# A change to a kernel

A Trainium2 kernel in raw Bass. Each change is traced through the code before it is run; then its result is given, and at the end why.

## The inputs

From the reference program:

~~~python
D_MODEL = 1024
BATCH = 1
SEQ = 512
DEPTH = 2
DEC_BATCH = 8
DEC_SEQ = 16
PAST_LEN = 512
CHUNK = 64
N_A_LAYERS = max(1, DEPTH // 2)
N_B_LAYERS = DEPTH - N_A_LAYERS
RMS_EPS = 1e-6
FFN_DIM = 2816
FFN_RES = 0.5
MLA_HEADS = 16
MLA_Q_LORA = 384
MLA_KV_LORA = 256
MLA_NOPE = 64
MLA_ROPE = 32
MLA_V = 64
ROPE_BASE = 10000.0
Q_BLOCK = 128
SWA_HEADS = 16
SWA_KV_HEADS = 4
SWA_HEAD_DIM = 64
SWA_REP = SWA_HEADS // SWA_KV_HEADS
WINDOW = 128
WINDOW_CHUNKS = WINDOW // CHUNK
N_BUCKETS = 32
MAX_DISTANCE = 128
NEG_INF = -1e30
kernel_name = "yoco_mla_swa_sink_macaron_step"
~~~

The reference program's inputs, by name, type and shape:

~~~text
x_prompt: float32 [1, 512, 1024]
x_sample: float32 [8, 16, 1024]
cache_mla_latent: float32 [1, 8, 512, 256]
cache_mla_krope: float32 [1, 8, 512, 32]
cache_swa_k: float32 [8, 128, 4, 64]
cache_swa_v: float32 [8, 128, 4, 64]
ffn_norm1: float32 [2, 1024]
ffn1_w_gate: float32 [2, 1024, 2816]
ffn1_w_up: float32 [2, 1024, 2816]
ffn1_w_down: float32 [2, 2816, 1024]
mix_norm: float32 [2, 1024]
ffn_norm2: float32 [2, 1024]
ffn2_w_gate: float32 [2, 1024, 2816]
ffn2_w_up: float32 [2, 1024, 2816]
ffn2_w_down: float32 [2, 2816, 1024]
mla_w_dq: float32 [1, 1024, 384]
mla_q_norm: float32 [1, 384]
mla_w_uq: float32 [1, 384, 1536]
mla_w_dkv: float32 [1, 1024, 288]
mla_kv_norm: float32 [1, 256]
mla_w_uk: float32 [1, 256, 16, 64]
mla_w_uv: float32 [1, 256, 16, 64]
mla_w_o: float32 [1, 1024, 1024]
kv_norm: float32 [1024]
w_kv_shared: float32 [1024, 512]
swa_w_q: float32 [1, 1024, 1024]
swa_sinks: float32 [1, 16]
swa_w_o: float32 [1, 1024, 1024]
rel_bias: float32 [32, 16]
final_norm: float32 [1024]
~~~

## The kernel

This version passes the check below. Parts that the changes do not touch are left out, as marked.

~~~python
import math
from contextlib import ExitStack
import numpy as np
import concourse.bass as bass
from concourse import mybir
F32 = mybir.dt.float32
F32R = mybir.dt.float32r
ALU = mybir.AluOpType
ACT = mybir.ActivationFunctionType
AX = mybir.AxisListType
P = 128
D = 1024
SEQ = 512
NB = 8
SQ = 16
T = SEQ + NB * SQ
PAST = 512
F = 2816
CHUNK = 64
EPS = 1e-6
NH = 16
QL, KL, NOPE, ROPE, VD = 384, 256, 64, 32, 64
KVH, REP, HD = 4, 4, 64
# ... lines 24 to 26 left out
DT = D // P
HT = T // 2
FT = F // P
FFN_LOOPS = (FT - 2) // 4
QKD = NOPE + ROPE
BAND = WIN + CHUNK
LKEYS = PAST + SQ
SKEYS = WIN + SQ
RELS = BAND + CHUNK
# ... lines 36 to 64 left out
N_MLA, N_KV, N_SWA, N_FINAL = 1, 3, 5, 7
ORDER = [(d, h) for h in range(2) for d in range(DT)]
SUM_OF = {0: 0, 1: 1, 2: 2, 3: 3, 4: 3, 5: 4, 6: 5, 7: 6}
ADDS = DT - 1
AHEAD = (0, 2, 6)
OWN_OF = {s: n for n, s in enumerate(AHEAD)}
SQ_BASE = {s: sum(DT if q in AHEAD else 2 * DT for q in range(s) if q != 4) for s in range(8)}
GU = 2 * FT
FFN_OUT = (FT // 2) * 2 * DT
N_OUT = 2 * DT
BIAS_GROUPS = 4
OUT_BASE, _n = {}, BIAS_GROUPS
for _name, _k in (("ffn0", FFN_OUT), ("wo", N_OUT), ("ffn1", FFN_OUT), ("ffn2", FFN_OUT),
                  ("swao", N_OUT), ("ffn3", FFN_OUT), ("end", 0)):
# ... lines 79 to 89 stand in the diff
STG = 3
S_SCALE = QKD ** -0.5
W_SCALE = HD ** -0.5
def at(it, step, value):
    return value if it is None else it * step + value
def half(h):
    return slice(h * HT, (h + 1) * HT)
def lot(i, n):
    return slice(i * n, (i + 1) * n)
def program(nc, a, ctx):
    sb = lambda name, cols, dt=F32: ctx.enter_context(nc.sbuf_tensor(name, [P, cols], dt))
    sem = lambda name: ctx.enter_context(nc.semaphore(name))
# ... lines 102 to 110 left out
    xs = sb("xs", DT * T)
    kvt = sb("kvt", 4 * T)
    spare = sb("spare", 4208)
    split = sb("split", 2 * DT * T, F32R)
    acts = sb("acts", 2 * 4 * T, F32R)
    x = xs[:, :].rearrange("p (d t) -> p d t", t=T)
    kv = kvt[:, :].rearrange("p (m t) -> p m t", t=T)
    sp_hi, sp_lo = (split[:, lot(i, DT * T)].rearrange("p (d t) -> p d t", t=T) for i in range(2))
    act_hi, act_lo = (acts[:, lot(i, 4 * T)].rearrange("p (f t) -> p f t", t=T) for i in range(2))
    rstd, std, acc = (work[:, lot(i, T)] for i in range(3))
    sq = work[:, 1920:3840].rearrange("p (s t) -> p s t", t=HT)
    gt = work[:, 3840:4480].rearrange("p (s t) -> p s t", t=HT)
    ut = work[:, 4480:5120].rearrange("p (s t) -> p s t", t=HT)
    eps, eps_q = consts[:, EPS_COL:EPS_COL + 1], consts[:, EPS_COL + 1:EPS_COL + 2]
    latf = spare[:, 0:2 * T].rearrange("p (m t) -> p m t", t=T)
    krf = spare[0:ROPE, 2 * T:3 * T]
    rope_cos, rope_sin = spare[:, 3 * T:4 * T], spare[:, 4 * T:5 * T]
    r_kv = spare[:, 5 * T:6 * T]
    r_q = acc
    cq = kvt[:, 0:3 * T].rearrange("p (m t) -> p m t", t=T)
# ... lines 131 to 137 stand in the diff
    c_latT = work[:, 0:4 * LKEYS].rearrange("p (s c k) -> p s c k", s=2, c=2)
    c_krT = [work[0:ROPE, 4 * LKEYS:5 * LKEYS], spare[0:ROPE, 3488:3488 + LKEYS]]
    c_lat = work[:, 5 * LKEYS:5 * LKEYS + 2048].rearrange("p (s k c) -> p s k c", s=2, k=4)
    s_p = spare[:, 1920:1920 + 2 * LKEYS].rearrange("p (s k) -> p s k", s=2)
    s_few = [kvt[0:SQ, 2048:2560], spare[0:SQ, 2976:3488]]
    s_pt = xs[:, 4096:5120].rearrange("p (k n) -> p k n", k=4)
    s_stat = spare[:, 4016:4032].rearrange("p (s k) -> p s k", s=2)
    ol_hi = acts[:, 0:4096].rearrange("p (c h t) -> p c h t", c=2, h=NH)
    ol_lo = split[:, 0:DT * T].rearrange("p (d t) -> p d t", t=T)[:, :, 0:SEQ].rearrange("p d (j t) -> p d j t", t=P)
# ... lines 147 to 152 left out
    wq_p = xs[:, 0:4096].rearrange("p (g n r q) -> p g n r q", g=2, n=8, r=REP)
    wq_s = xs[:, 4096:5120].rearrange("p (g b r q) -> p g b r q", g=2, b=NB, r=REP)
# ... lines 155 to 162 left out
    w_vn = spare[0:SQ, 3696:4208]
    psa = ctx.enter_context(nc.psum_tensor("psa", [P, 4, 512], F32))
    psb = ctx.enter_context(nc.psum_tensor("psb", [P, 4, 512], F32))
    consts_in, bias_out, parked, x_back, tables_in, rope_in, ident_in = (sem(s) for s in (
        "consts_in", "bias_out", "parked", "x_back", "tables_in", "rope_in", "ident_in"))
    x_in = [sem(f"x_in{h}") for h in range(2)]
    landed = [sem(f"w_landed{i}") for i in range(RAW_SLOTS)]
    w_hi, w_lo = sem("w_hi"), sem("w_lo")
    n_hi, n_lo, n_sq, n_own, n_sum, n_std, n_rstd, n_gain = (sem(s) for s in (
        "n_hi", "n_lo", "n_sq", "n_own", "n_sum", "n_std", "n_rstd", "n_gain"))
    warmed = sem("warmed")
    n_acc = [sem(f"n_acc{h}") for h in range(2)]
    gu_mm, gate_out, up_out, silu_done, prod_done, act_hid, act_split = (sem(s) for s in (
        "gu_mm", "gate_out", "up_out", "silu_done", "prod_done", "act_hid", "act_split"))
    out_mm, x_upd, stored, kr_stored = (sem(s) for s in ("out_mm", "x_upd", "stored", "kr_stored"))
    y_done = [sem(f"y_done{h}") for h in range(2)]
    proj_mm, proj_out = sem("proj_mm"), sem("proj_out")
    m_sq, m_sum, m_std, m_rstd = (sem(s) for s in ("m_sq", "m_sum", "m_std", "m_rstd"))
# ... lines 181 to 187 stand in the diff
        "s_mm", "s_stats", "s_exp", "s_nrm", "s_tr", "s_ptd", "s_fewd", "s_pv", "s_olat"))
    qk_in, v_in = [sem(f"qk_in{i}") for i in range(2)], [sem(f"v_in{i}") for i in range(2)]
    kr_in = sem("kr_in")
    a_mm, a_stats, a_exp, a_nrm, a_tr, a_ptd, a_pv, a_hid, a_out = (sem(s) for s in (
        "a_mm", "a_stats", "a_exp", "a_nrm", "a_tr", "a_ptd", "a_pv", "a_hid", "a_out"))
    v_tr, v_out, wb_in, wk_in, wk_new = (sem(s) for s in ("v_tr", "v_out", "wb_in", "wk_in", "wk_new"))
    wk_ins = [sem(f"wk_in{i}") for i in range(2)]
    b_hid, b_sink = sem("b_hid"), sem("b_sink")
    b_mm, b_s, b_stats, b_exp, b_nrm, b_tr, b_ptd, b_pv, b_out, b_vn = (sem(s) for s in (
# ... lines 197 to 201 left out
    def tiles(u, first, n=1):
        if first < 16:
            return wa_hi[:, u % 2, first * P:(first + n) * P], wa_lo[:, u % 2, first * P:(first + n) * P]
        return wb_hi[:, u % 4, (first - 16) * P:(first - 16 + n) * P], wb_lo[:, u % 4, (first - 16) * P:(first - 16 + n) * P]
    def used(u, j):
# ... lines 207 to 214 left out
        return proj_mm, PROJ_BASE[name] + PROJ_USED[name][k]
    def load_piece(sp, u, j, it=None):
# ... lines 217 to 220 left out
        src = a["w"][p, :, 0:n] if it is None else a["w"][bass.ds(it * 12 + p, 1), :, :].rearrange("o p n -> p (o n)")
        sp.dma_start(raw[:, (p % RAW_SLOTS) * PIECE:(p % RAW_SLOTS) * PIECE + n], src).then_inc(landed[p % RAW_SLOTS], 16)
    def load_unit(sp, u, it=None):
        for j in range(len(PIECES[u])):
            load_piece(sp, u, j, it)
    def split_hi(act, u, j, it=None):
# ... lines 227 to 239 left out
        nc.scalar.activation(slots(u, j)[0][:, 0:n], raw[:, (p % RAW_SLOTS) * PIECE:(p % RAW_SLOTS) * PIECE + n],
                             ACT.Copy).then_inc(w_hi, 1)
    def split_lo(pool, u, j, it=None):
# ... lines 243 to 245 left out
        hi, lo = slots(u, j)
        nc.gpsimd.tensor_tensor(lo[:, 0:n], raw[:, (p % RAW_SLOTS) * PIECE:(p % RAW_SLOTS) * PIECE + n],
                                hi[:, 0:n].bitcast(F32), ALU.subtract).then_inc(w_lo, 1)
# ... lines 249 to 251 left out
    def split_lo_unit(pool, u, it=None):
        for j in range(len(PIECES[u])):
            split_lo(pool, u, j, it)
    def mm3(ps, w, xx, first, last):
        nc.tensor.matmul(ps, w[0], xx[1], start=first, stop=False)
        nc.tensor.matmul(ps, w[1], xx[0], start=False, stop=False)
        return nc.tensor.matmul(ps, w[0], xx[0], start=False, stop=last)
    def x_ready(eng, s, i):
# ... lines 260 to 264 left out
        elif s in (2, 6):
            if i % DT == 0:
                done = OUT_BASE["wo" if s == 2 else "swao"] + N_OUT - (2 if i == 0 else 0)
                eng.wait_ge(out_mm, done)
                eng.wait_ge(x_upd, done)
        elif s == 4:
            if i == 0:
                eng.wait_ge(proj_mm, PROJ_BASE["kv"] + 8)
# ... lines 273 to 287 left out
    def norm_add(eng, s, i, squares=None):
        d, h = ORDER[i]
        if d:
            eng.wait_ge(*(squares or (n_sq, SQ_BASE[s] + i + 1)))
            done = ADDS * SUM_OF[s] + d - 1
            if done:
                eng.wait_ge(n_acc[h], done)
# ... lines 295 to 318 left out
    def dve_norm(dve, s, i):
# ... lines 320 to 322 left out
        nc.vector.scalar_tensor_tensor(out=sp_lo[:, d, half(h)], in0=x[:, d, half(h)],
                                       scalar=consts[:, DT * s + d:DT * s + d + 1],
                                       in1=sp_hi[:, d, half(h)].bitcast(F32), op0=ALU.mult,
                                       op1=ALU.subtract).then_inc(n_lo, 1)
    def dve_norm_ahead(dve, s, i):
        d, h = ORDER[i]
        done = DT * OWN_OF[s] + d
# ... lines 330 to 333 left out
        nc.vector.tensor_tensor(out, x[:, d, half(h)], x[:, d, half(h)], ALU.mult).then_inc(n_own, 1)
# ... lines 335 to 341 left out
    def pe_norm_sum(pe, s, h):
        pe.wait_ge(n_acc[h], ADDS * (SUM_OF[s] + 1))
        nc.tensor.matmul(sum_bank(s, h), ones[:, :], acc[:, half(h)], start=True, stop=True).then_inc(n_sum, 1)
# ... lines 345 to 352 left out
    def dve_rstd(dve, s, h):
        r = SUM_OF[s]
        dve.wait_ge(n_std, 2 * r + h + 1)
        nc.vector.reciprocal(rstd[:, half(h)], std[:, half(h)]).then_inc(n_rstd, 1)
    def pe_gate_up(pe, i, it, off, h, bank_free=None):
# ... lines 358 to 364 left out
        for k in range(DT):
            if it is None and off == 0:
                pe.wait_ge(n_lo, 16 * N_FFN[i] + h * DT + k + 1)
# ... lines 368 to 406 left out
    def act_gate_up(act, i, it, off):
        if i or off >= 2:
            act.wait_ge(out_mm, at(it, 32, OUT_BASE[f"ffn{i}"] + N_OUT * max(off // 2 - 1, 0)))
        for h in range(2):
# ... lines 411 to 414 left out
            nc.scalar.activation(act_hi[:, off % 4, half(h)], ut[:, h, :], ACT.Copy).then_inc(act_hid, 1)
# ... lines 416 to 454 left out
    def dve_scaled(dve, i, it, off, h):
# ... lines 456 to 459 left out
        nc.vector.tensor_tensor(gt[:, h, :], psa[:, 2 * h, 0:HT], rstd[:, half(h)], ALU.mult).then_inc(gate_out, 1)
        nc.vector.tensor_tensor(ut[:, h, :], psa[:, 2 * h + 1, 0:HT], rstd[:, half(h)], ALU.mult).then_inc(up_out, 1)
    def dve_product(dve, i, it, off, h):
# ... lines 463 to 465 left out
        nc.vector.tensor_tensor(ut[:, h, :], gt[:, h, :], ut[:, h, :], ALU.mult).then_inc(prod_done, 1)
        dve.wait_ge(act_hid, at(it, 8, n + 1))
        nc.vector.tensor_tensor(act_lo[:, off % 4, half(h)], ut[:, h, :],
                                act_hi[:, off % 4, half(h)].bitcast(F32), ALU.subtract).then_inc(act_split, 1)
# ... lines 470 to 473 left out
    def dve_out(dve, base, it, g, q, d, h, scale):
        dve.wait_ge(out_mm, at(it, 32, base + g + q + 1))
        nc.vector.scalar_tensor_tensor(out=x[:, d, half(h)], in0=psb[:, q % 4, 0:HT], scalar=scale,
                                       in1=x[:, d, half(h)], op0=ALU.mult, op1=ALU.add).then_inc(x_upd, 1)
# ... lines 478 to 510 left out
    def pe_weights(pe, u):
        pe.wait_ge(w_lo, FIRST_PIECE[u] + len(PIECES[u]))
    def pe_bank(pe, name, g, entry):
        n = PROJ_BASE[name] + g
        if g < 4 and entry:
            for s, v in entry:
                pe.wait_ge(s, v)
        elif n >= 4:
            pe.wait_ge(proj_out, n - 3)
        return n % 4
    def act_squares(act, src, m, name):
        for h in range(2):
            for k in range(m):
                act.wait_ge(proj_out, PROJ_BASE[name] + 2 * k + h + 1)
                nc.scalar.activation(sq[:, 2 * k + h, :], src[:, k, half(h)], ACT.Square).then_inc(m_sq, 1)
    def pe_sums(pe, m, done, bank):
        for h in range(2):
            pe.wait_ge(m_sq, done + m * (h + 1))
# ... lines 529 to 531 left out
    def act_m_std(act, n, bank, first, e=eps, over=1.0):
        act.wait_ge(*first)
        for h in range(2):
            act.wait_ge(m_sum, first_sum(bank) + h + 1)
            nc.scalar.activation(std[:, half(h)], psb[:, bank + h, 0:HT], ACT.Sqrt, bias=e, scale=over / n).then_inc(m_std, 1)
    def first_sum(bank):
        return 0 if bank == 2 else 2
    def dve_m_rstd(dve, dst, first):
        for h in range(2):
            dve.wait_ge(m_std, first + h + 1)
            nc.vector.reciprocal(dst[:, half(h)], std[:, half(h)]).then_inc(m_rstd, 1)
        dve.wait_ge(m_rstd, first + 2)
    U = lambda name, k=0: UNIT_OF[name][k]
    def pe_latent_proj(pe):
        for name in ("lat", "dq"):
            pe_weights(pe, U(name))
            for g in range(6):
                m, h = g // 2, g % 2
                bank = pe_bank(pe, name, g, [(up_out, GU)] if name == "lat" else None)
                for k in range(DT):
                    if name == "lat" and m == 0:
                        pe.wait_ge(n_lo, 16 * N_MLA + h * DT + k + 1)
                    last = mm3(psa[:, bank, 0:HT], tiles(U(name), m * DT + k), (sp_hi[:, k, half(h)], sp_lo[:, k, half(h)]),
                               k == 0, k == DT - 1)
                last.then_inc(proj_mm, 1)
                if name == "lat" and m == 0:
                    pe.wait_ge(x_upd, OUT_BASE["wo"])
                    pe_norm_sum(pe, N_MLA, h)
                if name == "dq" and g == 1:
                    pe_sums(pe, 2, 0, 2)
        pe_weights(pe, U("uk"))
        pe.wait_ge(lat_split, 2)
        for g in range(8):
            bank = pe_bank(pe, "uk", g, None)
            for k in range(2):
                last = mm3(psa[:, bank, :], tiles(U("uk"), k * 8 + g), (lat_hi[:, k, :], lat_lo[:, k, :]), k == 0, k == 1)
            last.then_inc(proj_mm, 1)
# ... lines 569 to 571 left out
        pe_weights(pe, U("uv"))
        for g in range(8):
            kt, e = g // 2, g % 2
            bank = pe_bank(pe, "uv", g, None)
            for k in range(2):
                hi, lo = tiles(U("uv"), k * 8 + e * 4, 4)
                last = mm3(psa[:, bank, :], (lat_hi[:, k, lot(kt, P)], lat_lo[:, k, lot(kt, P)]), (hi, lo), k == 0, k == 1)
            last.then_inc(proj_mm, 1)
        for g in range(24):
            m, h = g // 2, g % 2
            if g % 12 == 0:
                pe_weights(pe, U("uq", g // 12))
            pe.wait_ge(cq_split, 3)
            bank = pe_bank(pe, "uq", g, None)
            for k in range(3):
                last = mm3(psa[:, bank, 0:HT], tiles(U("uq", m // 6), (m % 6) * 3 + k), (cq_hi[:, k, half(h)], cq_lo[:, k, half(h)]),
# ... lines 588 to 601 stand in the diff
        act_std(act, N_MLA, 1)
        split_hi_unit(act, U("dq"))
        act_squares(act, latf, 2, "lat")
        act_m_std(act, KL, 2, (n_rstd, 2 * (SUM_OF[N_MLA] + 1)))
        split_hi_unit(act, U("uk"))
        for m in range(2):
            act.wait_ge(lat_fin, 2 * m + 2)
            nc.scalar.activation(lat_hi[:, m, :], latf[:, m, 0:SEQ], ACT.Copy).then_inc(lat_hid, 1)
        split_hi_unit(act, U("uv"))
        act.wait_ge(m_sum, 2)
        act_squares(act, cq, 3, "dq")
        act_m_std(act, QL, 0, (m_rstd, 2), eps_q, S_SCALE ** -2)
        act.wait_ge(proj_mm, PROJ_BASE["uk"])
        for m in range(3):
            nc.scalar.activation(cq_hi[:, m, :], cq[:, m, :], ACT.Copy,
                                 scale=consts[:, GQ_COL + m:GQ_COL + m + 1]).then_inc(cq_hid, 1)
        for u in UNIT_OF["uq"]:
            split_hi_unit(act, u)
        for m in range(8):
# ... lines 621 to 629 stand in the diff
        if j >= STG:
            eng.wait_ge(stg_out[j % STG], 16 * (j // STG))
        return stg[j % STG]
    def dve_latent_proj(dve):
        for h in range(2):
            dve_rstd(dve, N_MLA, h)
        dve.wait_ge(n_rstd, 2 * (SUM_OF[N_MLA] + 1))
        def scaled(name, g, dst, scale, rows=P):
            n = PROJ_BASE[name] + g
            dve.wait_ge(proj_mm, n + 1)
            nc.vector.tensor_tensor(dst, psa[0:rows, n % 4, 0:HT], scale[0:rows, half(g % 2)], ALU.mult).then_inc(proj_out, 1)
        dve.wait_ge(bias_out, 16)
        for g in range(6):
            m, h = g // 2, g % 2
            scaled("lat", g, latf[:, m, half(h)] if m < 2 else krf[:, half(h)], rstd, P if m < 2 else ROPE)
        dve.wait_ge(rope_in, 32)
        dve.wait_ge(proj_out, PROJ_BASE["dq"])
        dve_rope(dve, krf, ROPE, 0)
        for g in range(2):
            scaled("dq", g, cq[:, g // 2, half(g % 2)], rstd)
        dve.wait_ge(roped, 4)
        dve_m_rstd(dve, r_kv, 0)
        for m in range(2):
            for h in range(2):
                nc.vector.scalar_tensor_tensor(out=latf[:, m, half(h)], in0=latf[:, m, half(h)],
                                               scalar=consts[:, GKV_COL + m:GKV_COL + m + 1], in1=r_kv[:, half(h)],
                                               op0=ALU.mult, op1=ALU.mult).then_inc(lat_fin, 1)
        for g in range(2, 6):
            scaled("dq", g, cq[:, g // 2, half(g % 2)], rstd)
        for m in range(2):
            dve.wait_ge(lat_hid, m + 1)
            nc.vector.tensor_tensor(lat_lo[:, m, :], latf[:, m, 0:SEQ], lat_hi[:, m, :].bitcast(F32), ALU.subtract).then_inc(lat_split, 1)
        dve.wait_ge(parked, 16)
        def staged_copy(name, g, j):
            n = PROJ_BASE[name] + g
            dve.wait_ge(proj_mm, n + 1)
            dst = stage_slot(dve, j)
            nc.vector.tensor_copy(dst[:, 0:SEQ], psa[:, n % 4, :]).then_inc(proj_out, 1)
        for g in range(8):
            staged_copy("uk", g, g)
        dve_m_rstd(dve, r_q, 2)
        for m in range(3):
            dve.wait_ge(cq_hid, m + 1)
            nc.vector.scalar_tensor_tensor(out=cq_lo[:, m, :], in0=cq[:, m, :], scalar=consts[:, GQ_COL + m:GQ_COL + m + 1],
                                           in1=cq_hi[:, m, :].bitcast(F32), op0=ALU.mult, op1=ALU.subtract).then_inc(cq_split, 1)
        for g in range(8):
            staged_copy("uv", g, 8 + g)
        for m in range(12):
            dst = stage_slot(dve, 16 + m)
            for h in range(2):
# ... lines 680 to 686 stand in the diff
                dve.wait_ge(roped, 4 * (m - 7) + 4)
# ... lines 688 to 698 stand in the diff
        if k:
            dve.wait_ge(roped, base)
            dve.wait_ge(lat_fin, 4)
        nc.vector.stream_shuffle(tt, t, [(i + ROPE // 2) % ROPE for i in range(ROPE)]).then_inc(roped, 1)
        dve.wait_ge(roped, base + 1)
        nc.vector.tensor_tensor(t, t, rope_cos[0:rows, :], ALU.mult).then_inc(roped, 1)
        nc.vector.tensor_tensor(tt, tt, rope_sin[0:rows, :], ALU.mult).then_inc(roped, 1)
        dve.wait_ge(roped, base + 3)
        nc.vector.tensor_tensor(t, t, tt, ALU.add).then_inc(roped, 1)
    def pe_sampled(pe):
        def scores(t):
# ... lines 710 to 713 left out
            if t >= 2:
                pe.wait_ge(s_exp, t - 1)
            else:
                pe.wait_ge(proj_out, PROJ_BASE["uvs"])
                pe.wait_ge(qrs_in, NH)
                pe.wait_ge(ident_in, 16)
                pe.wait_ge(roped, 4)
            rows = lot(m, P)
            for c in range(2):
                keys, out = lot(c, LKEYS // 2), psa[:, 2 * (t % 2) + c, 0:LKEYS // 2]
                for ct in range(2):
                    nc.tensor.matmul(out, qlat[:, ct, b, rows], c_latT[:, s, ct, keys], start=ct == 0, stop=False)
                last = nc.tensor.matmul(out, qrs[:, b, rows], c_krT[s][:, keys], start=False, stop=True)
            last.then_inc(s_mm, 1)
        def turn(t):
# ... lines 729 to 733 left out
            if m:
                for ct in range(2):
                    nc.tensor.transpose(few[:, (2 + ct) * P:(3 + ct) * P], latf[:, ct, SEQ + b * SQ:SEQ + (b + 1) * SQ], ident[:, :])
            nc.tensor.transpose(few[:, lot(m, P)], s_p[:, t % 2, SEQ:SEQ + SQ], ident[:, :])
# ... lines 738 to 742 left out
        def values(b):
# ... lines 744 to 749 left out
            for ct in range(2):
                out = psb[:, 3, lot(ct, 2 * P)]
                for kt in range(4):
                    nc.tensor.matmul(out, c_lat[:, s, kt, lot(ct, P)], s_pt[:, kt, :], start=kt == 0, stop=False)
                last = nc.tensor.matmul(out, s_few[s][:, (2 + ct) * P:(3 + ct) * P], s_few[s][:, 0:2 * P], start=False, stop=True)
            last.then_inc(s_pv, 1)
        scores(0)
        scores(1)
        for t in range(2 * NB):
            turn(t)
            if t + 2 < 2 * NB:
                scores(t + 2)
            if t and t % 2 == 0:
                values(t // 2 - 1)
# ... lines 764 to 774 stand in the diff
    SPLIT_TURNS = {1: (U("uvs"), 0), 3: (U("uvs"), 1), 5: (U("wo"), 0), 7: (U("wo"), 1), 9: (U("wo"), 2)}
    def pool_sampled(pool):
        for b in range(NB):
            fresh = slice(SEQ + b * SQ, SEQ + (b + 1) * SQ)
            if b >= 2:
                pool.wait_ge(s_mm, 2 * (b - 1))
            elif b == 0:
                pool.wait_ge(proj_out, PROJ_BASE["ukT"])
# ... lines 783 to 787 left out
    def act_sampled(act):
        def exps(t):
# ... lines 790 to 793 left out
            nc.scalar.activation(s_p[:, t % 2, :].rearrange("p (c k) -> p c k", c=2), s_scores(t), ACT.Exp,
                                 bias=st[:, 1:2], accum_out=st[:, 2:3]).then_inc(s_exp, 1)
        exps(0)
        for t in range(2 * NB):
            b, m = t // 2, t % 2
            if t in SPLIT_TURNS:
                split_hi(act, *SPLIT_TURNS[t])
            if t + 1 < 2 * NB:
                exps(t + 1)
            act.wait_ge(s_tr, t + 1)
            if m == 0 and b:
                act.wait_ge(s_pv, b)
# ... lines 806 to 811 stand in the diff
            if t >= 2:
                dve.wait_ge(s_nrm, 2 * (t - 1))
            st = s_stat[:, t % 2, :]
            nc.vector.reduce_max(st[:, 1:2], s_scores(t), AX.XY, negate=True).then_inc(s_stats, 1)
        def norm(t):
            dve.wait_ge(s_exp, t + 1)
            st = s_stat[:, t % 2, :]
            nc.vector.reciprocal(st[:, 3:4], st[:, 2:3]).then_inc(s_nrm, 1)
            dve.wait_ge(s_nrm, 2 * t + 1)
            nc.vector.tensor_scalar(s_p[:, t % 2, :], s_p[:, t % 2, :], st[:, 3:4], None, ALU.mult).then_inc(s_nrm, 1)
        def latents(b):
            dve.wait_ge(s_pv, b + 1)
            for ct in range(2):
                src = psb[:, 3, lot(ct, 2 * P)].rearrange("p (d j q) -> p d j q", d=4, j=4)
                hi = ol_hi[:, ct, :, lot(b, SQ)].rearrange("p (d j) q -> p d j q", d=4)
                lo = ol_lo[:, 4 * ct:4 * ct + 4, :, lot(b, SQ)]
                nc.vector.tensor_copy(hi, src).then_inc(s_olat, 1)
                dve.wait_ge(s_olat, 4 * b + 2 * ct + 1)
                nc.vector.tensor_tensor(lo, src, hi.bitcast(F32), ALU.subtract).then_inc(s_olat, 1)
        for t in range(2 * NB):
            stats(t)
            norm(t)
            if t % 2 == 0 and t >= 4:
# ... lines 835 to 848 stand in the diff
            h, i = t // 4, t % 4
            if i == 0:
                pe.wait_ge(qk_in[h % 2], 48 * (h // 2 + 1))
                if h < 2:
                    pe.wait_ge(kr_in, 32)
            if t >= 4:
                pe.wait_ge(a_exp, t - 3)
            else:
                pe.wait_ge(proj_out, PROJ_BASE["kv"])
            n = P * (i + 1)
            nc.tensor.matmul(psa[:, t % 4, 0:n], p_q[:, h % 2, lot(i, P)], p_k[:, h % 2, 0:n], start=True, stop=True).then_inc(a_mm, 1)
# ... lines 860 to 866 left out
        def values(t):
# ... lines 868 to 874 left out
            for j in range(i + 1):
                last = nc.tensor.matmul(psb[lot(e, VD), 2 + e, lot(i, P)], p_v[:, (h // 2) % 2, j, lot(e, VD)],
                                        p_pt[:, t % 3, lot(j, P)], start=j == 0, stop=j == i)
            last.then_inc(a_pv, 1)
        pe.wait_ge(s_olat, 4 * NB)
# ... lines 880 to 888 left out
    def act_prompt(act):
# ... lines 890 to 897 left out
        def head_hi(h):
            rows = lot(h % 2, VD)
            act.wait_ge(a_pv, 4 * h + 4)
            nc.scalar.activation(sp_hi[rows, h // 2, 0:SEQ], psb[rows, 2 + h % 2, :], ACT.Copy).then_inc(a_hid, 1)
        exps(0)
        for t in range(NTASK):
# ... lines 904 to 911 left out
            nc.scalar.activation(p_pt[:, t % 3, 0:n], psb[:, t % 2, 0:n], ACT.Copy).then_inc(a_ptd, 1)
# ... lines 913 to 915 left out
    def dve_prompt(dve):
        def mask(t):
            dve.wait_ge(a_mm, t + 1)
            nc.vector.memset(psa[0:CHUNK, t % 4, (t % 4) * P + CHUNK:(t % 4 + 1) * P], NEG).then_inc(a_stats, 1)
        def maximum(t):
# ... lines 921 to 923 left out
            nc.vector.reduce_max(p_stat[:, t % 4, 1:2], psa[:, t % 4, 0:P * (t % 4 + 1)], AX.X, negate=True).then_inc(a_stats, 1)
# ... lines 925 to 927 left out
        def norm(t):
            dve.wait_ge(a_nrm, 2 * t + 1)
            n = P * (t % 4 + 1)
            nc.vector.tensor_scalar(p_p[:, t % 4, 0:n], p_p[:, t % 4, 0:n], p_stat[:, t % 4, 3:4], None, ALU.mult).then_inc(a_nrm, 1)
        def head_out(h):
            rows = lot(h % 2, VD)
            dve.wait_ge(a_hid, h + 1)
            nc.vector.tensor_tensor(sp_lo[rows, h // 2, 0:SEQ], psb[rows, 2 + h % 2, :], sp_hi[rows, h // 2, 0:SEQ].bitcast(F32),
                                    ALU.subtract).then_inc(a_out, 1)
# ... lines 937 to 982 left out
    def pe_kv(pe):
        for g in range(8):
# ... lines 985 to 987 left out
            bank = pe_bank(pe, "kv", g, [(up_out, 2 * GU)])
            for k in range(DT):
                if m == 0:
                    pe.wait_ge(n_lo, 16 * N_KV + h * DT + k + 1)
                last = mm3(psa[:, bank, 0:HT], tiles(U("kv", m // 3), (m % 3) * DT + k), (sp_hi[:, k, half(h)], sp_lo[:, k, half(h)]),
                           k == 0, k == DT - 1)
            last.then_inc(proj_mm, 1)
# ... lines 995 to 1003 left out
    def pool_kv(pool):
        pool_norm(pool, N_KV)
        split_lo_unit(pool, U("kv", 1))
        split_lo_unit(pool, U("ffn2"))
    def dve_kv(dve):
# ... lines 1009 to 1011 left out
        for g in range(8):
            n = PROJ_BASE["kv"] + g
            dve.wait_ge(proj_mm, n + 1)
            nc.vector.tensor_tensor(kv[:, g // 2, half(g % 2)], psa[:, n % 4, 0:HT], rstd[:, half(g % 2)], ALU.mult).then_inc(proj_out, 1)
        for i in range(N_OUT):
            dve_norm(dve, 4, i)
    def w_parts(n):
        if n < 2:
            return [(0, CHUNK * (n + 1), 0, 0)]
        return [(0, WIN, n % 2, (n - 2) // 2), (WIN, CHUNK, n % 2, n // 2)]
    NW = (SEQ // CHUNK) * KVH
    NSW = (NB // 2) * KVH
    WO_TURNS = {6 + 2 * j: (U("swao", 0), j) for j in range(3)} | {18 + 2 * j: (U("swao", 1), j) for j in range(3)}
    def w_keys(n):
        return CHUNK * (min(n, 2) + 1)
    def pe_window(pe):
        pe.wait_ge(x_upd, OUT_BASE["swao"])
        pe.wait_ge(proj_out, PROJ_BASE["swaq"])
        for j in range(4):
            for odd in range(2):
                first = P * j + CHUNK * odd
                n = min(P, SEQ - first)
                for g2 in range(2):
# ... lines 1035 to 1054 stand in the diff
            if t >= 4:
                pe.wait_ge(b_s, t - 3)
            k0, kn = CHUNK * max(0, n - 2), w_keys(n)
            for rp in range(2):
                q = wq_p[rows, g // 2, n, 2 * rp:2 * rp + 2, :].rearrange("p r q -> p (r q)")
                last = nc.tensor.matmul(psa[:, t % 4, rp * BAND:rp * BAND + kn], q, kv[rows, g // 2, k0:k0 + kn], start=True, stop=True)
            last.then_inc(b_mm, 1)
        def turn(t):
# ... lines 1063 to 1066 left out
            else:
                pe.wait_ge(n_std, 2 * (SUM_OF[N_SWA] + 1))
# ... lines 1069 to 1072 left out
        def values(t):
            n, g = t // KVH, t % KVH
            e, bank = g % 2, 2 + (t // 2) % 2
# ... lines 1076 to 1079 left out
            for i, (c0, kn, odd, tile) in enumerate(parts):
                last = nc.tensor.matmul(psb[lot(e, HD), bank, 0:2 * P], w_v[0:kn, odd, tile, g * HD:(g + 1) * HD],
                                        w_pt[0:kn, t % 2, i, :], start=i == 0, stop=i == len(parts) - 1)
            last.then_inc(b_pv, 1)
        pe.wait_ge(proj_out, PROJ_BASE["end"])
# ... lines 1085 to 1093 left out
        def s_scores(t):
            bp, g = t // KVH, t % KVH
            rows = lot(g % 2, HD)
# ... lines 1097 to 1118 left out
        def s_values(t):
            bp, g = t // KVH, t % KVH
            e, bank = g % 2, 2 + (t // 2) % 2
# ... lines 1122 to 1142 left out
    def act_window(act):
        for j in range(4):
            act.wait_ge(v_tr, j + 1)
            act_v = psb[:, j, :].rearrange("p (o n) -> p o n", o=2)
            nc.scalar.activation(w_v[:, 0, j, :], act_v[:, 0, :], ACT.Copy).then_inc(v_out, 1)
            n = P if j < 3 else CHUNK
            nc.scalar.activation(w_v[0:n, 1, j, :], act_v[0:n, 1, :], ACT.Copy).then_inc(v_out, 1)
# ... lines 1150 to 1160 left out
        def heads_hi(t):
            n, g2, bank = t // KVH, (t % KVH) // 2, 2 + (t // 2) % 2
            act.wait_ge(b_pv, t + 1)
            nc.scalar.activation(sp_hi[:, g2 * REP:(g2 + 1) * REP, lot(n, CHUNK)], psb[:, bank, 0:2 * P].rearrange("p (r q) -> p r q", r=REP),
                                 ACT.Copy).then_inc(b_hid, 1)
# ... lines 1166 to 1186 left out
        def s_heads_hi(t):
            g2, bank = (t % KVH) // 2, 2 + (t // 2) % 2
            act.wait_ge(b_pv, NW + t + 1)
            nc.scalar.activation(pair(sp_hi, t), psb[:, bank, 0:P].rearrange("p (b r q) -> p r b q", b=2, r=REP), ACT.Copy).then_inc(b_hid, 1)
        act.wait_ge(b_pv, NW)
        s_exps(0)
        for t in range(NSW):
# ... lines 1194 to 1199 left out
            nc.scalar.activation(w_pt[:, t % 2, 0, 0:P], psb[:, t % 2, 0:P], ACT.Copy).then_inc(b_ptd, 1)
            if t % KVH == 0:
# ... lines 1202 to 1204 left out
                nc.scalar.activation(w_vn, psa[0:SQ, 3, :], ACT.Copy).then_inc(b_vn, 1)
# ... lines 1206 to 1208 left out
    def pair(out, t):
        bp, g2 = t // KVH, (t % KVH) // 2
        cols = slice(SEQ + 2 * bp * SQ, SEQ + 2 * (bp + 1) * SQ)
        return out[:, g2 * REP:(g2 + 1) * REP, cols].rearrange("p r (b q) -> p r b q", b=2)
    def pool_window(pool):
        pool_norm(pool, N_SWA)
        split_lo_unit(pool, U("swaq", 1))
        def new_keys(bp):
            if bp >= 2:
                pool.wait_ge(b_mm, NW + KVH * (bp - 1))
            for b2 in range(2):
                b = 2 * bp + b2
                nc.gpsimd.tensor_copy(w_kc[:, 2 * (bp % 2) + b2, :, WIN:SKEYS], kv[:, 0:2, SEQ + b * SQ:SEQ + (b + 1) * SQ]).then_inc(wk_new, 1)
        for t in range(NW):
            if t >= 3:
                pool.wait_ge(b_exp, 2 * (t - 2))
            elif t == 0:
                pool.wait_ge(n_std, 2 * (SUM_OF[N_SWA] + 1))
            if t == 3:
                pool.wait_ge(proj_out, PROJ_BASE["end"])
# ... lines 1229 to 1232 left out
            if t == 0:
                split_lo_unit(pool, U("swaq", 2))
# ... lines 1235 to 1238 left out
            nc.gpsimd.tensor_copy(w_p[:, t % 3, 0, 0:1], consts[:, SINKS_COL + t % KVH:SINKS_COL + t % KVH + 1]).then_inc(b_sink, 1)
            if t in (4, 8):
                new_keys(t // KVH + 1)
    def dve_window(dve):
        for h in range(2):
            dve_rstd(dve, N_SWA, h)
        dve.wait_ge(n_rstd, 2 * (SUM_OF[N_SWA] + 1))
# ... lines 1246 to 1260 stand in the diff
            dve.wait_ge(b_mm, t + 1)
            if t >= 3:
                dve.wait_ge(b_tr, t - 2)
            src = psa[:, t % 4, 0:2 * BAND].rearrange("p (r k) -> p r k", r=2)[:, :, 0:kn]
            nc.vector.scalar_tensor_tensor(out=w_p[:, t % 3, :, 1:1 + kn], in0=src, scalar=W_SCALE,
                                           in1=w_bias[:, 2 * g:2 * g + 2, BAND - kn:BAND], op0=ALU.mult, op1=ALU.add).then_inc(b_s, 1)
        def maximum(t):
# ... lines 1268 to 1275 left out
        def norm(t):
            kn = w_keys(t // KVH)
            dve.wait_ge(b_nrm, 3 * t + 1)
            for rp in range(2):
                nc.vector.tensor_scalar(w_p[:, t % 3, rp, 1:1 + kn], w_p[:, t % 3, rp, 1:1 + kn], w_stat[:, t % 3, 14 + rp:15 + rp], None,
                                        ALU.mult).then_inc(b_nrm, 1)
        def heads_lo(t):
            n, g2, bank = t // KVH, (t % KVH) // 2, 2 + (t // 2) % 2
            dve.wait_ge(b_hid, t // 2 + 1)
            out = slice(g2 * REP, (g2 + 1) * REP)
            nc.vector.tensor_tensor(sp_lo[:, out, lot(n, CHUNK)], psb[:, bank, 0:2 * P].rearrange("p (r q) -> p r q", r=REP),
                                    sp_hi[:, out, lot(n, CHUNK)].bitcast(F32), ALU.subtract).then_inc(b_out, 1)
# ... lines 1288 to 1301 left out
        def s_biased(t):
# ... lines 1303 to 1305 left out
            for b2 in range(2):
                rows = lot(b2, HD)
                nc.vector.scalar_tensor_tensor(out=w_p[rows, t % 3, 0, 1:1 + SKEYS], in0=psa[rows, t % 3, b2 * SKEYS:(b2 + 1) * SKEYS], scalar=W_SCALE,
                                               in1=w_sbias[rows, t % KVH, :], op0=ALU.mult, op1=ALU.add).then_inc(b_s, 1)
# ... lines 1310 to 1318 left out
        def s_norm(t):
            dve.wait_ge(b_nrm, 3 * NW + 2 * t + 1)
            nc.vector.tensor_scalar(w_p[:, t % 3, 0, 1:1 + SKEYS], w_p[:, t % 3, 0, 1:1 + SKEYS], w_stat[:, t % 3, 14:15], None, ALU.mult).then_inc(b_nrm, 1)
        def s_heads_lo(t):
            bank = 2 + (t // 2) % 2
            dve.wait_ge(b_hid, (NW + t) // 2 + 1)
            nc.vector.tensor_tensor(pair(sp_lo, t), psb[:, bank, 0:P].rearrange("p (b r q) -> p r b q", b=2, r=REP), pair(sp_hi, t).bitcast(F32),
                                    ALU.subtract).then_inc(b_out, 1)
# ... lines 1327 to 1339 left out
    def sp_start(sp):
# ... lines 1341 to 1350 left out
        sp.dma_start(spare[0:BUCKETS, 0:NH], a["rel_bias"]).then_inc(tables_in, 16)
        sp.dma_start(spare[0:BUCKETS, NH:NH + RELS], a["onehot"]).then_inc(tables_in, 16)
# ... lines 1353 to 1359 left out
    def dve_bias(dve):
        n = RELS // BIAS_GROUPS
        for q in range(BIAS_GROUPS):
            dve.wait_ge(out_mm, q + 1)
            nc.vector.tensor_copy(spare[0:NH, L_ROW.start + q * n:L_ROW.start + (q + 1) * n], psb[0:NH, q, 0:n]).then_inc(x_upd, 1)
    def sp_latent(sp):
# ... lines 1366 to 1368 left out
        sp.wait_ge(n_lo, 16 * (N_MLA + 1))
# ... lines 1370 to 1379 left out
        def store(j, dst, src, s, v):
            sp.wait_ge(s, v)
            sp.dma_start(dst, src).then_inc(stg_out[j % STG], 16)
# ... lines 1383 to 1396 left out
        sp.wait_ge(proj_out, PROJ_BASE["ukT"])
        load_keys(sp, 0)
        load_keys(sp, 1)
        for i in range(STG):
            sp.wait_ge(stg_out[i], 16 * ((28 - i + STG - 1) // STG))
        sp.wait_ge(qrs_in, NH)
# ... lines 1403 to 1416 left out
        sp.wait_ge(s_pv, NB)
# ... lines 1418 to 1420 left out
        for s in range(2):
            sp.dma_start(p_k[NOPE:QKD, s, :], a["krope_out"][:, 0:SEQ]).then_inc(kr_in, 16)
        for h in range(NH):
# ... lines 1424 to 1426 left out
            sp.dma_start(p_q[0:NOPE, s, :], a["q_park"][lot(h, NOPE), 0:SEQ]).then_inc(qk_in[s], 16)
            sp.dma_start(p_q[NOPE:QKD, s, :], a["qr_park"][lot(h, ROPE), 0:SEQ]).then_inc(qk_in[s], 16)
            sp.dma_start(p_k[0:NOPE, s, :], a["k_park"][lot(h, NOPE), :]).then_inc(qk_in[s], 16)
# ... lines 1430 to 1441 left out
    def sp_window(sp):
        load_unit(sp, U("swaq", 0))
        load_unit(sp, U("swaq", 1))
        sp.wait_ge(n_sq, SQ_BASE[N_SWA] + N_OUT)
        sp.wait_ge(n_lo, 16 * (N_SWA + 1))
        sp.dma_start(a["park"], xs[:, :]).then_inc(parked, 16)
        load_unit(sp, U("swaq", 2))
        sp.wait_ge(n_std, 2 * (SUM_OF[N_SWA] + 1))
        sp.wait_ge(bias_out, 16)
        for h in range(NH):
            g, r = h // REP, h % REP
            rows = a["l_park"][h * CHUNK * RELS + CHUNK - 1:h * CHUNK * RELS + CHUNK - 1 + CHUNK * (RELS - 1)].rearrange("(q w) -> q w", w=RELS - 1)
            sp.dma_start(w_bias[lot(r % 2, CHUNK), 2 * g + r // 2, :], rows[:, 0:BAND]).then_inc(wb_in, 16)
            for b2 in range(2):
                sp.dma_start(w_sbias[b2 * HD + r * SQ:b2 * HD + (r + 1) * SQ, g, :], rows[0:SQ, 0:SKEYS]).then_inc(wb_in, 16)
        sp.wait_ge(proj_out, PROJ_BASE["end"])
# ... lines 1458 to 1473 left out
    def _(sp):
# ... lines 1475 to 1479 left out
        sp.dma_start(a["l_park"].rearrange("(h q w) -> h q w", q=CHUNK, w=RELS),
                     spare[0:NH, L_ROW].rearrange("h (o w) -> h o w", o=1).to_broadcast([NH, CHUNK, RELS])).then_inc(bias_out, 16)
# ... lines 1482 to 1486 left out
        sp.wait_ge(proj_out, PROJ_BASE["swaq"])
# ... lines 1488 to 1540 left out
    def _(pool):
# ... lines 1542 to 1562 left out
        for d in range(DT):
            pool.wait_ge(n_gain, d + 1)
            nc.gpsimd.tensor_tensor(x[:, d, half(0)], x[:, d, half(0)], rstd[:, half(0)], ALU.mult).then_inc(y_done[0], 1)
    @block.vector
    def _(dve):
        for i in range(4):
            dve_norm(dve, 0, i)
        for j in range(2):
            dve.wait_ge(w_hi, j + 1)
            hi, lo = slots(0, j)
            nc.vector.tensor_tensor(lo, raw[:, lot(j, PIECE)], hi.bitcast(F32), ALU.subtract).then_inc(w_lo, 1)
# ... lines 1574 to 1591 left out
        for d in range(DT):
            dve.wait_ge(n_gain, DT + d + 1)
            nc.vector.tensor_tensor(x[:, d, half(1)], x[:, d, half(1)], rstd[:, half(1)], ALU.mult).then_inc(y_done[1], 1)
# ... lines 1595 to 1612 left out
def pack_weights(i):
# ... lines 1614 to 1632 left out
    uk, uv = i["mla_w_uk"][0].reshape(KL, -1), i["mla_w_uv"][0].reshape(KL, -1)
# ... lines 1634 to 1636 left out
    uq = i["mla_w_uq"][0].reshape(QL, NH, QKD)
# ... lines 1638 to 1652 left out
def device_inputs(i):
    rows = np.concatenate([i["x_prompt"].reshape(-1, D), i["x_sample"].reshape(-1, D)])
# ... lines 1655 to 1659 left out
    cols = [per_partition(v) for v in norms + [i["mla_q_norm"][0], i["mla_kv_norm"][0]]] + [sink_p, sink_s]
# ... lines 1661 to 1679 left out
def kernel(**inputs):
# ... lines 1681 to 1693 left out
    y, lat, krope = tokens("y_out", slice(None)), tokens("lat_out", slice(None)), r["krope_out"].T
# ... lines 1695 to 1700 left out
~~~

## The check

Each version is built for the chip and then run in the instruction-level simulator with its race detector on. The run must end, and the outputs must be finite and agree with the reference within bounds. A version can fail by a data race, a semaphore race, a deadlock, NaN or inf, wrong values, a read of memory that it has not written, or a refusal by the build. The simulator fills memory that was never written with NaN and refuses most reads of bytes that still belong to an earlier tile. The race detector takes semaphore waits and drains, with what follows from them, as order. Queue order serves between TensorE's matmuls and transposes, except in the row-tile case below; on another engine it does not order a compute instruction's write after an earlier compute instruction's read, whatever the distance. It also counts as data races, when nothing orders them, two engines on one PSUM bank and 32-partition quadrant, reads included; two matmuls from different row tiles of one tiling mode into one bank and quadrant; and two Pool instructions in which different Q7 cores both read or both write the same 16 partitions, the cores being counted from each operand's start partition. A wait on an engine's compute instruction covers its earlier compute instructions. Most reads of SBUF or PSUM bytes last written under another tensor's name are refused, padding included.

## Change 1, to the kernel above

~~~diff
--- before.py
+++ after.py
@@ -79,11 +79,11 @@
     OUT_BASE[_name] = _n
     _n += _k
 PROJ_BASE, _n = {}, 0
-for _name, _k in (("lat", 6), ("dq", 6), ("uk", 8), ("uv", 8), ("uq", 24), ("ukT", 16), ("uvs", 16),
+for _name, _k in (("lat", 6), ("dq", 6), ("uk", 8), ("uv", 8), ("uq", 24), ("ukT", 8), ("uvs", 8),
                   ("kv", 8), ("swaq", 16), ("end", 0)):
     PROJ_BASE[_name] = _n
     _n += _k
-PROJ_USED = {"lat": [6], "dq": [6], "uk": [8], "uv": [8], "uq": [12, 24], "ukT": [16], "uvs": [16],
+PROJ_USED = {"lat": [6], "dq": [6], "uk": [8], "uv": [8], "uq": [12, 24], "ukT": [8], "uvs": [8],
              "kv": [6, 8], "swaq": [6, 12, 16]}
 OUT_USED = [6, 12, 16]
 BY_UNIT = [(d, h) for ds in ((0, 1, 2), (3, 4, 5), (6, 7)) for h in range(2) for d in ds]
@@ -131,7 +131,7 @@
     turned = r_kv
     stg = [work[:, 3840:4480], work[:, 4480:5120], xs[:, 4096:4736]]
     lat_hi, lat_lo = (acts[:, lot(i, 2 * SEQ)].rearrange("p (m t) -> p m t", t=SEQ) for i in range(2))
-    qs_hi, qs_lo = (acts[:, 2048 + i * 1024:3072 + i * 1024].rearrange("p (m t) -> p m t", t=P) for i in range(2))
+    qs_hi, qs_lo = (split[:, 4096 + lot(i, 2048).start:4096 + lot(i, 2048).stop].rearrange("p (m e t) -> p m e t", e=2, t=P) for i in range(2))
     cq_hi, cq_lo = (split[:, lot(i, 3 * T)].rearrange("p (m t) -> p m t", t=T) for i in range(2))
     qlat = xs[:, 0:4096].rearrange("p (c b n) -> p c b n", c=2, b=NB)
     qrs = kvt[0:ROPE, 0:2048].rearrange("p (b n) -> p b n", b=NB)
@@ -181,7 +181,7 @@
     lat_fin, lat_hid, lat_split, cq_hid, cq_split, qs_hid, qs_split, roped, uv_hid = (sem(s) for s in (
         "lat_fin", "lat_hid", "lat_split", "cq_hid", "cq_split", "qs_hid", "qs_split", "roped", "uv_hid"))
     stg_out = [sem(f"stg_out{i}") for i in range(STG)]
-    qrs_in = sem("qrs_in")
+    qrs_in, qs_zero = sem("qrs_in"), sem("qs_zero")
     ck_in, cv_in = ([sem(f"{n}_in{i}") for i in range(2)] for n in ("ck", "cv"))
     s_new = sem("s_new")
     s_mm, s_stats, s_exp, s_nrm, s_tr, s_ptd, s_fewd, s_pv, s_olat = (sem(s) for s in (
@@ -588,14 +588,12 @@
                            k == 0, k == 2)
             last.then_inc(proj_mm, 1)
         pe_weights(pe, U("ukT"))
-        for g in range(NH):
-            p, e = g // 2, g % 2
-            rows = slice(NOPE * e, NOPE * (e + 1))
-            bank = pe_bank(pe, "ukT", g, None)
+        for p in range(NH // 2):
+            bank = pe_bank(pe, "ukT", p, None)
             pe.wait_ge(qs_split, p + 1)
             for ct in range(2):
-                hi, lo = tiles(U("ukT"), 2 * p + ct)
-                last = mm3(psa[:, bank, lot(ct, P)], (hi[rows, :], lo[rows, :]), (qs_hi[rows, p, :], qs_lo[rows, p, :]), True, True)
+                last = mm3(psa[:, bank, lot(ct, 2 * P)], tiles(U("ukT"), 2 * p + ct),
+                           (qs_hi[:, p, :, :].rearrange("p e t -> p (e t)"), qs_lo[:, p, :, :].rearrange("p e t -> p (e t)")), True, True)
             last.then_inc(proj_mm, 1)
     def act_latent_proj(act):
         act_std(act, N_MLA, 0)
@@ -621,9 +619,18 @@
             act.wait_ge(proj_out, PROJ_BASE["uq"] + 2 * m + 2)
             if m == 5:
                 split_hi_unit(act, U("ukT"))
-            nc.scalar.activation(qs_hi[:, m, :], stg[(16 + m) % STG][:, SEQ:T], ACT.Copy).then_inc(qs_hid, 1)
+            act.wait_ge(qs_zero, 2)
+            for e in range(2):
+                rows = lot(e, NOPE)
+                done = nc.scalar.activation(qs_hi[rows, m, e, :], stg[(16 + m) % STG][rows, SEQ:T], ACT.Copy)
+            done.then_inc(qs_hid, 1)
     def pool_latent_proj(pool):
-        for name in ("dq", "uk", "uv", "uq", "ukT"):
+        split_lo_unit(pool, U("dq"))
+        split_lo_unit(pool, U("uk"))
+        pool.wait_ge(proj_mm, PROJ_BASE["uk"])
+        for part in (qs_hi, qs_lo):
+            nc.gpsimd.memset(part[:, :, :, :].bitcast(F32), 0.0).then_inc(qs_zero, 1)
+        for name in ("uv", "uq", "ukT"):
             for u in UNIT_OF[name]:
                 split_lo_unit(pool, u)
     def stage_slot(eng, j):
@@ -680,7 +687,10 @@
                 scaled("uq", 2 * m + h, dst[:, half(h)], r_q)
             if m < 8:
                 dve.wait_ge(qs_hid, m + 1)
-                nc.vector.tensor_tensor(qs_lo[:, m, :], dst[:, SEQ:T], qs_hi[:, m, :].bitcast(F32), ALU.subtract).then_inc(qs_split, 1)
+                for e in range(2):
+                    rows = lot(e, NOPE)
+                    done = nc.vector.tensor_tensor(qs_lo[rows, m, e, :], dst[rows, SEQ:T], qs_hi[rows, m, e, :].bitcast(F32), ALU.subtract)
+                done.then_inc(qs_split, 1)
             else:
                 dve.wait_ge(proj_out, PROJ_BASE["uq"] + 2 * m + 2)
                 dve_rope(dve, dst, P, m - 7)
@@ -688,11 +698,13 @@
                 for e in range(P // ROPE):
                     nc.vector.tensor_copy(qrs[:, :, lot((m - 8) * (P // ROPE) + e, SQ)],
                                           dst[lot(e, ROPE), SEQ:T].rearrange("r (b q) -> r b q", q=SQ)).then_inc(qrs_in, 1)
-        for g in range(NH):
-            n = PROJ_BASE["ukT"] + g
+        for p in range(NH // 2):
+            n = PROJ_BASE["ukT"] + p
             dve.wait_ge(proj_mm, n + 1)
-            nc.vector.tensor_copy(qlat[:, :, :, lot(g, SQ)],
-                                  psa[:, n % 4, 0:2 * P].rearrange("p (c b q) -> p c b q", c=2, b=NB)).then_inc(proj_out, 1)
+            for e in range(2):
+                done = nc.vector.tensor_copy(qlat[:, :, :, lot(2 * p + e, SQ)],
+                                             psa[:, n % 4, :].rearrange("p (c e b q) -> p c e b q", c=2, e=2, b=NB)[:, :, e, :, :])
+            done.then_inc(proj_out, 1)
     def dve_rope(dve, t, rows, k):
         base = 4 * k
         tt = turned[0:rows, :]
@@ -764,11 +776,13 @@
         values(NB - 1)
         pe_weights(pe, U("uvs"))
         pe.wait_ge(s_olat, 4 * NB)
-        for g in range(NH):
-            bank = pe_bank(pe, "uvs", g, [(s_exp, 2 * NB)])
+        for p in range(NH // 2):
+            bank = pe_bank(pe, "uvs", p, [(s_exp, 2 * NB)])
             for k in range(2):
-                hi, lo = tiles(U("uvs"), k * 8 + g // 2)
-                last = mm3(psa[:, bank, 0:P], (hi, lo), (ol_hi[:, k, g, :], ol_lo[:, (k * NH + g) // 4, g % 4, :]), k == 0, k == 1)
+                j = 2 * p % 4
+                hi = ol_hi[:, k, 2 * p:2 * p + 2, :].rearrange("p e t -> p (e t)")
+                lo = ol_lo[:, (k * NH + 2 * p) // 4, j:j + 2, :].rearrange("p e t -> p (e t)")
+                last = mm3(psa[:, bank, 0:2 * P], tiles(U("uvs"), k * 8 + p), (hi, lo), k == 0, k == 1)
             last.then_inc(proj_mm, 1)
     def s_scores(t):
         return psa[:, 2 * (t % 2):2 * (t % 2) + 2, 0:LKEYS // 2]
@@ -806,6 +820,12 @@
             nc.scalar.activation(s_pt[:, :, lot(m, P)], psb[:, t % 2, :].rearrange("p (k n) -> p k n", k=4), ACT.Copy).then_inc(s_ptd, 1)
             if m:
                 nc.scalar.activation(s_few[b % 2], psb[0:SQ, 2, :], ACT.Copy).then_inc(s_fewd, 1)
+        for p in range(NH // 2):
+            n = PROJ_BASE["uvs"] + p
+            act.wait_ge(proj_mm, n + 1)
+            for e in range(2):
+                done = nc.scalar.activation(sp_hi[lot(e, VD), p, SEQ:T], psa[lot(e, VD), n % 4, lot(e, P)], ACT.Copy)
+            done.then_inc(uv_hid, 1)
     def dve_sampled(dve):
         def stats(t):
             dve.wait_ge(s_mm, t + 1)
@@ -835,14 +855,13 @@
                 latents(t // 2 - 2)
         latents(NB - 2)
         latents(NB - 1)
-        for g in range(NH):
-            n = PROJ_BASE["uvs"] + g
-            rows = lot(g % 2, VD)
-            dve.wait_ge(proj_mm, n + 1)
-            hi, lo = sp_hi[rows, g // 2, SEQ:T], sp_lo[rows, g // 2, SEQ:T]
-            nc.vector.tensor_copy(hi, psa[rows, n % 4, 0:P]).then_inc(uv_hid, 1)
-            dve.wait_ge(uv_hid, g + 1)
-            nc.vector.tensor_tensor(lo, psa[rows, n % 4, 0:P], hi.bitcast(F32), ALU.subtract).then_inc(proj_out, 1)
+        for p in range(NH // 2):
+            n = PROJ_BASE["uvs"] + p
+            dve.wait_ge(uv_hid, p + 1)
+            for e in range(2):
+                rows = lot(e, VD)
+                done = nc.vector.tensor_tensor(sp_lo[rows, p, SEQ:T], psa[rows, n % 4, lot(e, P)], sp_hi[rows, p, SEQ:T].bitcast(F32), ALU.subtract)
+            done.then_inc(proj_out, 1)
     NTASK = 4 * NH
     def pe_prompt(pe):
         def scores(t):
@@ -1035,20 +1054,19 @@
                     last = nc.tensor.transpose(psb[0:n, j, (2 * odd + g2) * P:(2 * odd + g2 + 1) * P], kv[:, 2 + g2, first:first + n], ident[:, :])
             last.then_inc(v_tr, 1)
         for g in range(16):
-            m, e = g // 2, g % 2
-            if m in (0, 3, 6) and e == 0:
-                pe_weights(pe, U("swaq", m // 3))
+            m, h = g // 2, g % 2
+            if g in (0, 6, 12):
+                pe_weights(pe, U("swaq", g // 6))
             bank = pe_bank(pe, "swaq", g, [(up_out, 3 * GU)])
-            cols = slice(0, SEQ) if e == 0 else slice(SEQ, T)
             for k in range(DT):
                 if m == 0:
-                    pe.wait_ge(n_lo, 16 * N_SWA + DT + k + 1)
-                last = mm3(psa[:, bank, 0:cols.stop - cols.start], tiles(U("swaq", m // 3), (m % 3) * DT + k),
-                           (sp_hi[:, k, cols], sp_lo[:, k, cols]), k == 0, k == DT - 1)
+                    pe.wait_ge(n_lo, 16 * N_SWA + h * DT + k + 1)
+                last = mm3(psa[:, bank, 0:HT], tiles(U("swaq", m // 3), (m % 3) * DT + k),
+                           (sp_hi[:, k, half(h)], sp_lo[:, k, half(h)]), k == 0, k == DT - 1)
             last.then_inc(proj_mm, 1)
             if m == 0:
                 pe.wait_ge(v_out, 8)
-                pe_norm_sum(pe, N_SWA, e)
+                pe_norm_sum(pe, N_SWA, h)
         def scores(t):
             n, g = t // KVH, t % KVH
             rows = lot(g % 2, HD)
@@ -1246,15 +1264,17 @@
         dve.wait_ge(parked, 32)
         for g in range(16):
             n = PROJ_BASE["swaq"] + g
-            m, e = g // 2, g % 2
+            m, h = g // 2, g % 2
             dve.wait_ge(proj_mm, n + 1)
-            if e == 0:
-                src = psa[:, n % 4, :].rearrange("p (n q) -> p n q", q=CHUNK)
-                dst, sc = wq_p[:, m // REP, :, m % REP, :], rstd[:, 0:SEQ].rearrange("p (n q) -> p n q", q=CHUNK)
-            else:
-                src = psa[:, n % 4, 0:P].rearrange("p (b q) -> p b q", q=SQ)
-                dst, sc = wq_s[:, m // REP, :, m % REP, :], rstd[:, SEQ:T].rearrange("p (b q) -> p b q", q=SQ)
-            nc.vector.tensor_tensor(dst, src, sc, ALU.mult).then_inc(proj_out, 1)
+            first, last = h * HT // CHUNK, min((h + 1) * HT, SEQ) // CHUNK
+            k = (last - first) * CHUNK
+            split_by = lambda t, q: t.rearrange("p (n q) -> p n q", q=q)
+            done = nc.vector.tensor_tensor(wq_p[:, m // REP, first:last, m % REP, :], split_by(psa[:, n % 4, 0:k], CHUNK),
+                                           split_by(rstd[:, h * HT:h * HT + k], CHUNK), ALU.mult)
+            if h:
+                done = nc.vector.tensor_tensor(wq_s[:, m // REP, :, m % REP, :], split_by(psa[:, n % 4, k:HT], SQ),
+                                               split_by(rstd[:, SEQ:T], SQ), ALU.mult)
+            done.then_inc(proj_out, 1)
         dve.wait_ge(wb_in, 48 * NH)
         def biased(t):
             g, kn = t % KVH, w_keys(t // KVH)
~~~

### Trace

1. Hunks in order.
 - Constants: `ukT` and `uvs` go from 16 to 8 in `PROJ_BASE` and `PROJ_USED`.
 - `qs_hi`/`qs_lo` move from `acts` to `split` and gain an axis `e`.
 - A semaphore `qs_zero` is added.
 - PE ukT: 8 groups over 128 rows, outputs `lot(ct, 2 * P)` of one psa bank.
 - ACT: two row-half copies per m, with a wait on `qs_zero`.
 - Pool: two memsets after a wait on `proj_mm`.
 - DVE: two row-half `qs_lo` writes; the ukT drain becomes two copies per bank.
 - PE uvs: 8 groups of 256 columns. ACT takes over the `sp_hi` copy and `uv_hid`; DVE keeps `sp_lo`.
 - PE/DVE swaq: columns split 320/320 instead of 512/128.

2. Counts. Bases are now lat 0, dq 6, uk 12, uv 20, uq 28, ukT 52, uvs 60, kv 68, swaq 76, end 92. Before: uvs 68, kv 84, swaq 100, end 116. All the shifted bases stay 0 mod 4, so `n % 4` gives the same bank for every g. ukT increments `proj_mm` and `proj_out` once for each p, 8 in all, and uvs likewise. `PROJ_USED` of 8 matches the last increment. The printed waits use the names, so they follow. Any literal in a left-out line, or a wait on `uv_hid` there, is not visible.

3. Placement of `qs`. `split` has 2*8*640 = 10240 columns. `qs_hi` is 4096:6144, `qs_lo` 6144:8192, each 8*2*128 = 2048. `cq_hi`/`cq_lo` are 0:1920 and 1920:3840, hence disjoint. The range does overlap `sp_hi` (0:5120) and `sp_lo` (5120:10240). Can a memset hit `sp` while PE still reads it? Pool runs `pool.wait_ge(proj_mm, PROJ_BASE["uk"])`, which is 12: 6 lat and 6 dq groups, the readers of `sp` here. PE waited `n_lo` for all k in both halves at lat g=0 and g=1, so the DVE writes and reads of `sp` are in that chain as well. The overlap is ordered.

4. Does that Pool wait deadlock? proj_mm 12 needs dq g=5 (n=11), whose bank wait is proj_out >= 8: lat's six and dq g=0,1. DVE issues the two dq ones after `rope_in` and the waits on `roped` in `dve_rope`. dq g=2 onward also needs `pe_sums`, thus `m_sq` from ACT, which needs dq's hi split and lat's `proj_out`. Pool has already split dq and uk by then. Does anything before proj_mm 12 need Pool's uv? The uv tiles are 0..15, in `wa_hi[:, u % 2, ...]`; with consecutive units uv shares dq's slot, so uv could not be written before dq is used (12) anyway. ACT's hi split of uv stands after the `lat_hid` copies and no dq matmul waits on it. SP's rope loads are in left-out lines, but the slot argument puts the new wait at a point that uv already had. No cycle shows.

5. Initialisation and order of the zero padding. For pair m, ACT writes rows 0:64 of `[m, 0]` and rows 64:128 of `[m, 1]`. The other two quarters come from the memsets, under the same tensor name. ACT waits `qs_zero` >= 2, then `done.then_inc(qs_hid, 1)` on the second copy; DVE waits `qs_hid` m+1, writes `qs_lo`, increments `qs_split`; PE waits p+1. The increment on the second instruction covers the first. Pool's writes thus reach ACT, DVE and PE by chained waits. m=0 and m=7 behave alike: `qs_split` ends at 8. Both memsets start at partition 0, so the Q7 cores agree on the partitions.

6. Is the memset legal? It writes fp32 zeros into SBUF through `.bitcast(F32)` of an F32R buffer; GPSIMD supports memset into SBUF. Would the build insist that an F32R matmul operand be produced as F32R? The Trainium skill does not say, and the printed code only bitcasts on reads. Zero is exact in either format, so values are safe; a residual doubt about the builder stays.

7. ukT arithmetic. `tiles(U("ukT"), 2*p+ct)` is 128 rows (heads 2p, 2p+1, 64 each) by 128 latent columns. The moving block is 256 columns: for column block e, rows of head 1-e are zero, so the product is head 2p+e alone. ct=0 fills 0:256 and ct=1 256:512 of one bank, each opening with start=True. The PSUM page of the Trainium skill says such a start clears bits over the bank, not data; ct=0 is already complete, so its data stays. Drain: `"p (c e b q)"` with c=2, e=2, b=8, q=16 is 512; `[:, :, e, :, :]` is [128,2,8,16], matching `qlat[:, :, :, lot(2p+e, 16)]`. p=7, e=1 gives 240:256. proj_out rises after both copies, and PE's n-3 wait guards reuse.

8. uvs. For k, `ol_hi[:, k, 2p:2p+2, :]` is contiguous 256. `ol_lo` has d=(16k+2p)//4 and j=2p%4, either 0 or 2, so `j:j+2` stays in one d: p=0 gives d 0, j 0; p=3, k=1 gives d=5, j 2; p=7, k=1 gives d=7, j 2. The product's rows are the two heads' V, its columns the two heads; rows `lot(e, 64)` with columns `lot(e, 128)` pick the diagonal blocks. Correct.

9. Bank use in uvs. ACT waits proj_mm 61+p, reads bank p%4 and increments `uv_hid`; DVE waits `uv_hid` p+1 before reading that bank, when ACT is on another bank. PE returns to the bank at p+4 after proj_out 60+p+1. For p<4, `s_exp` 16 frees the banks. No two engines meet. `sp_hi[..., SEQ:T]` is columns 512:640 of each d; `ol_lo` uses 0:512, so PE's concurrent reads are disjoint. The earlier `cq` and `qs` uses of those bytes precede proj_mm 61. `ol_lo` also covers old `qs_hi` bytes in 4096:5120; latents run after `s_pv`, long after the ukT matmuls.

10. Can ACT's new loop block the engines it waits on? It stands after all 16 turns, so `s_ptd` and `s_fewd` are issued. PE's uvs needs `s_olat` 32 from DVE, needing only `s_pv`, and the weights, whose hi parts ACT split at t=1 and 3. It closes. `proj_out` 68 at the prompt's start implies ACT's copies too, through DVE's wait.

11. swaq. PE h=0 waits n_lo 80+k+1, h=1 80+8+k+1; `ORDER` puts half 0 first, so the counts match the halves read. Output is 320 columns, within a bank. g=0,6,12 load units 0,1,2 for m=0,3,6. DVE h=0: chunks 0:5, k=320. h=1: chunks 5:8, k=192, rstd 320:512, then psa 192:320 as 8x16 with rstd 512:640 into `wq_s`. Each tensor_tensor has one PSUM input. The rstd wait covers both halves, and `pe_norm_sum` keeps its h order. Half 1 of `sp` may still be being written while half 0 is read; the bytes are disjoint.

12. Row-half operands on ACT and DVE start at 0 or 64 on every side, so two SBUF inputs share a quadrant. Operands are legal apart from the doubt in step 6.

13. Weighing: no race, cycle or wrong index was found. The riskiest new access is the memset over live `sp` bytes, closed by `pool.wait_ge(proj_mm, PROJ_BASE["uk"])`, with readers closed by `act.wait_ge(qs_zero, 2)`. The remaining risk is the builder's view of the F32 write, then unseen lines. The forecast is a pass.

Verdict before the run: it passes the check (chance of passing: 77 in 100).

### Result

The version passed the check.

## Why change 1 passed

A near version failed with a data race:

~~~text
RaceCondition: Serialization hazard (Pool instruction with Q7 core 4 writing SBUF partitions 64-79 then Pool instruction with Q7 core 0 writing SBUF partitions 64-79): the earlier instruction is Pool instruction #98 and engine Pool is only synchronized with Pool instructions through #96 when the current instruction issues; two Q7 cores both reading, or both writing, the same 16 SBUF partitions at the same time can corrupt data and hang the Pool engine (seen on trn2 hardware). Make the Pool engine wait for the earlier instruction's completion before it issues the current one.
Earlier instruction:
[cut]
~~~

From that version to this one:

~~~diff
--- before.py
+++ after.py
@@ -589,5 +589,4 @@
             last.then_inc(proj_mm, 1)
         pe_weights(pe, U("ukT"))
-        pe.wait_ge(qs_zero, 4)
         for p in range(NH // 2):
             bank = pe_bank(pe, "ukT", p, None)
@@ -621,4 +620,5 @@
             if m == 5:
                 split_hi_unit(act, U("ukT"))
+            act.wait_ge(qs_zero, 2)
             for e in range(2):
                 rows = lot(e, NOPE)
@@ -629,7 +629,6 @@
         split_lo_unit(pool, U("uk"))
         pool.wait_ge(proj_mm, PROJ_BASE["uk"])
-        for e in range(2):
-            for part in (qs_hi, qs_lo):
-                nc.gpsimd.memset(part[lot(e, NOPE), :, 1 - e, :].bitcast(F32), 0.0).then_inc(qs_zero, 1)
+        for part in (qs_hi, qs_lo):
+            nc.gpsimd.memset(part[:, :, :, :].bitcast(F32), 0.0).then_inc(qs_zero, 1)
         for name in ("uv", "uq", "ukT"):
             for u in UNIT_OF[name]:
~~~

The place most easily broken is the Pool zero fill. The version that passed writes `part[:, :, :, :]`, so both memsets start at partition 0 and Q7 core k holds partitions 16k to 16k+15 in each. No 16-partition group changes core from one memset to the next.

The near version filled only the empty quarters with `part[lot(e, NOPE), :, 1 - e, :]`: two memsets on partitions 0-63, then two on 64-127. With cores counted from the operand's start partition, partitions 64-79 belong to core 0 in a memset that starts at 64 and to core 4 in an instruction that starts at 0. The message names core 4 writing 64-79, then core 0 writing them, with Pool known synchronised only through #96 when the earlier one is #98. Likely the later is the first `e = 1` memset and the earlier a full-height Pool write such as a `split_lo`; the operands are cut off. The rule comes from the check and the message.

Full fills also cover the quarters that ACT and DVE write. `act.wait_ge(qs_zero, 2)` puts ACT's copies after both memsets, and DVE follows through `qs_hid`. `pool.wait_ge(proj_mm, PROJ_BASE["uk"])` keeps the zeros behind the projection matmuls that still read `sp_hi` and `sp_lo`.

On a chip. No chip run of this version is shown, and a pass in the simulator leaves that open.

The trace in hindsight. Step 5 decided it: "Both memsets start at partition 0, so the Q7 cores agree on the partitions", together with the `qs_zero` chain. Step 3 closed the overlap with live `sp` bytes.

Step 13 calls the memset over `sp` the riskiest access; the near version broke on the core map, which step 5 closed in one clause.

Step 2 misstates two old bases: before the change swaq began at 92 and end at 108, not 100 and 116. The shifts are still multiples of 4, so its conclusion on banks holds. The pass settles the builder doubt of step 6: the F32 memset of an F32R buffer is accepted. Step 4 rested partly on left-out lines, the SP loads and the slot map ("with consecutive units"); the pass shows no deadlock there. Step 2 left unseen literals open, and none broke the run.

To carry over. When Pool fills are cut to partition sub-ranges, compare each operand's start partition with those of earlier Pool instructions that Pool has not waited for: where both read or both write the same 16 partitions, a different start gives them to another Q7 core, and the later instruction needs a wait that covers the earlier one's completion, or an explicit drain.
